# A change to a kernel

A Trainium2 kernel in raw Bass. Each change is traced through the code before it is run; then its result is given, and at the end why.

## The inputs

From the reference program:

~~~python
D_MODEL = 1024
BATCH = 1
SEQ = 256
DEPTH = 2
CHUNK = 64
Q_BLOCK = 128
P_DIM = 256
MLA_HEADS = 8
MLA_NOPE = 64
MLA_ROPE = 32
MLA_V = 64
Q_LORA = 256
KV_LORA = 256
ROPE_BASE = 10000.0
SB_HEADS = 8
SB_DIM = 64
FOX_HEADS = 16
FOX_DIM = 64
D_FF = ((-(-8 * D_MODEL // 3)) + 255) // 256 * 256
DEEPNORM_ALPHA = (2.0 * DEPTH) ** 0.25
DEEPNORM_BETA = (8.0 * DEPTH) ** -0.25
N_EVEN = (DEPTH + 1) // 2
N_ODD = DEPTH // 2
IN_A = Q_LORA + KV_LORA + MLA_ROPE
IN_B = 3 * SB_HEADS * SB_DIM
IN_C = 3 * FOX_HEADS * FOX_DIM + FOX_HEADS
MIX_A = MLA_HEADS * MLA_V + SB_HEADS * SB_DIM
MIX_C = FOX_HEADS * FOX_DIM
DEPTH_2 = 1
D_MIX = D_MODEL
RET_HEADS = 4
RET_DK = 128
RET_DV = 128
RET_CHUNK = 128
NSA_HEADS = 8
NSA_KV_GROUPS = 2
NSA_HPG = NSA_HEADS // NSA_KV_GROUPS
NSA_DH = 64
CMP_LEN = 32
CMP_STRIDE = 16
CMP_HID = 256
SEL_BLOCK = 64
SEL_TOPN = 16
WINDOW = 512
FORCED_SCORE = 1e9
ROPE_THETA = 10000.0
PEER_HEADS = 8
PEER_NKEYS = 128
PEER_TOPK = 16
PEER_DQ = 256
def setup_inputs(seed=0):
    out = dict(first_inputs(seed))
    for name, value in second_inputs(seed + 1).items():
        if name != "x":
            out[name + "_2"] = value
    return out
def setup_inputs(seed=0):
    import zlib
    import numpy as np
    out = dict(_drawn_inputs(seed))
    spreads = {}
    factors = {'a_q_norm': 8.0,
     'a_kv_norm': 8.0,
     'ple_b_gate': 8.0,
     'b_ada_2': 3.448,
     'g_norm_mix_2': 8.0,
     'pe_cmp_k_2': 8.0,
     'pe_cmp_v_2': 8.0,
     'w_cmp_k1_2': 3.569,
     'b_cmp_k1_2': 8.0,
     'w_cmp_k2_2': 3.546,
     'b_cmp_v1_2': 40.966,
     'g_norm_ffn_2': 7.647,
     'g_norm_final_2': 7.789}
    for name, (base, spread) in spreads.items():
        noise = np.random.default_rng([zlib.crc32(name.encode()), seed]).standard_normal(out[name].shape)
        drawn = base * np.exp(spread * noise) if base else spread * noise
        out[name] = __import__('jax').numpy.asarray(drawn.astype(out[name].dtype))
    for name, factor in factors.items():
        out[name] = (out[name] * factor).astype(out[name].dtype)
    return out
~~~

## The kernel

This version passes the check below. Parts that the changes do not touch are left out, as marked.

~~~python
from contextlib import ExitStack
import numpy as np
import concourse.bass as bass
from concourse import mybir
F32 = mybir.dt.float32
F32R = mybir.dt.float32r
U32 = mybir.dt.uint32
ALU = mybir.AluOpType
ACT = mybir.ActivationFunctionType
AX = mybir.AxisListType
ENG = mybir.EngineType
P = 128
S = 256
NT = S // P
D = 1024
KD = D // P
HALF = 512
F = 2816
KF = F // P
ALPHA = 4.0 ** 0.25
NH = 8
DH = 64
FOXH = 16
CHUNK = 64
NOPE, ROPE = 64, 32
QKD = NOPE + ROPE
RH, RDK = 4, 128
NCB = (S - 32) // 16 + 1
CMPH = 256
# ... lines 30 to 39 left out
KEEP = {}
# ... lines 41 to 57 left out
class Lane:
    def __init__(self, nc, engine, name):
        self.e, self.sem, self.n, self.seen = engine, nc.alloc_semaphore(f"{name}_done"), 0, {}
    def did(self, instruction):
        instruction.then_inc(self.sem, 1)
        self.n += 1
        return (self.sem, self.n)
    def wait(self, *results):
        for r in results:
            if r is None:
                continue
            sem, value = r
            if self.seen.get(id(sem), 0) < value:
                self.e.wait_ge(sem, value)
                self.seen[id(sem)] = value
def build(nc, a, out, dbg=None):
# ... lines 74 to 76 left out
    T, C, V, G = pe.e, act.e, dve.e, pool.e
    lanes = (pe, act, dve, pool)
    base = ExitStack()
    def barrier(who=lanes):
        for lane in who:
            lane.wait(*[(o.sem, o.n) for o in lanes if o.n], used_to_now())
    def release():
        barrier((act, dve, pool))
    def sb(stack, name, shape, dt=F32):
        return stack.enter_context(nc.sbuf_tensor(name, shape, dt))
    def load(engine, dst, src, name):
        sem = nc.alloc_semaphore(f"ld_{name}")
        engine.dma_start(dst, src).then_inc(sem, 16)
        return (sem, 16)
    bank = [base.enter_context(nc.psum_tensor(f"bank{i}", [P, HALF], F32))[:, :] for i in range(8)]
# ... lines 92 to 94 left out
    xh = sb(base, "xh", [P, KD, S], F32R)
    xl = sb(base, "xl", [P, KD, S], F32R)
# ... lines 97 to 103 left out
    ident = keep[:, slice(*KEEP["ident"])]
    iota = keep[:, slice(*KEEP["iota"])]
    ones = keep[:, slice(*KEEP["ones"])]
    def vcol(name, k=0, n=1):
        return vec[:, VEC[name][0] + k:VEC[name][0] + k + n]
# ... lines 109 to 114 left out
    def load_piece(slot, q):
        src = stream[bass.ds(q, 1)].rearrange("a p n -> (a p) n")
        sp.dma_start(ring[slot][:, :], src).then_inc(landed[slot], 16)
# ... lines 118 to 129 left out
    def split(q, i=None, low=V):
# ... lines 131 to 135 left out
        C.activation(wh[q % AHEAD][:, :], ring[slot][:, :], ACT.Copy).then_inc(s_high, 1)
        low.wait_ge(s_high, s + (q + 1))
        low.tensor_tensor(wl[q % AHEAD][:, :], ring[slot][:, :], wh[q % AHEAD][:, :],
                          ALU.subtract).then_inc(s_low, 1)
    def piece_ops(q, s, products):
        T.wait_ge(s_low, s + (q + 1))
        products(wh[q % AHEAD], wl[q % AHEAD]).then_inc(s_used, 1)
    def step(products, low=V):
# ... lines 144 to 150 left out
    def mm3(o, left, right, start, stop):
        T.matmul(o, left[0], right[0], start=start, stop=False, skip_group_check=True)
        T.matmul(o, left[0], right[1], start=False, stop=False, skip_group_check=True)
        return T.matmul(o, left[1], right[0], start=False, stop=stop, skip_group_check=True)
    operand = {"ready": []}
    def need_x(k):
        if operand["ready"]:
            pe.wait(operand["ready"][k // 2])
    def project(left, nk, dst, width=HALF):
        per = PIECE // width
        for k0 in range(0, nk, per):
            def products(h, l, k0=k0):
                for kk in range(min(per, nk - k0)):
                    k = k0 + kk
                    if left[0] is xh:
                        need_x(k)
                    for t in range(NT):
                        ts = slice(t * P, (t + 1) * P)
                        last = mm3(dst[t], (left[0][:, k, ts], left[1][:, k, ts]),
                                   (h[:, kk * width:(kk + 1) * width], l[:, kk * width:(kk + 1) * width]),
                                   k == 0, k == nk - 1)
                return last
            done = step(products)
        return done
    def feature_piece(dst, low=V):
        def products(h, l):
            for k in range(KD):
                need_x(k)
                last = mm3(dst, (h[:, k * P:(k + 1) * P], l[:, k * P:(k + 1) * P]),
# ... lines 180 to 190 stand in the diff
            C.dma_start(ada["tile"][n % 2][:, :], a["w_ada"][n]).then_inc(ada["sem"][n % 2], 16)
        if n >= 1:
            m = n - 1
            t = ada["tile"][m % 2]
            dve.wait((ada["sem"][m % 2], 16 * (m // 2 + 1)), ada["cond"])
            ada["done"].append(dve.did(V.tensor_tensor_reduce(
                out=t[:, :], in0=t[:, :], in1=ada["silu_c"][:, :], scale=1.0, scalar=0.0,
                op0=ALU.mult, op1=ALU.add, accum_out=mod[:, m:m + 1])))
        ada["next"] = n + 1
    def turn(src, dst_banks, ready):
        out = []
        for j in range(KD // 2):
            pe.wait(*ready[j])
            for kk in range(2):
                for t in range(NT):
                    k = 2 * j + kk
                    last = T.transpose(dst_banks[j][:, kk * S + t * P:kk * S + (t + 1) * P],
                                       src[:, t, k * P:(k + 1) * P], ident)
            out.append(pe.did(last))
# ... lines 210 to 238 stand in the diff
    uid = [0]
# ... lines 240 to 257 stand in the diff
        e = dve.did(V.tensor_scalar(var[:, :], mv[:, :, 1], 1e-5, None, ALU.add))
        r = rsqrt(rstd[:, :], var[:, :], e)
        dve.wait(r)
        normed = []
        nb = dve.did(V.scalar_tensor_tensor(nbias[:, :], mv[:, 0, 0:1], -1.0, rstd[:, 0:1], ALU.mult, ALU.mult))
        act.wait(nb)
        normed.append(act.did(C.activation(z[:, 0, :], z[:, 0, :], ACT.Identity, bias=nbias[:, 0:1], scale=rstd[:, 0:1])))
        normed.append(dve.did(V.tensor_scalar(z[:, 1, :], z[:, 1, :], mv[:, 1, 0:1], rstd[:, 1:2],
                                              ALU.subtract, ALU.mult)))
        turned = turn(z, bank[4:8], [normed] * 4)
        for t in range(NT):
            pool.wait(normed[t])
            m = pool.did(G.tensor_tensor(x[:, t, :], z[:, t, :], rows[0], ALU.mult))
            pool.wait(m)
            xd = pool.did(G.tensor_tensor(x[:, t, :], x[:, t, :], rows[1], ALU.add))
        lo = split_banks(bank[4:8], turned, lambda k: vcol(g, k), lambda k: vcol(b, k), tmp)
        return lo, xd
    def rope(dst, src, cos, sin, h, d, scope_tiles, ready, free=None):
# ... lines 276 to 282 left out
        dve.wait(*ready, free)
# ... lines 284 to 300 left out
    def deliver(j, b, done):
        src = b[:, :].rearrange("p (a t) -> p a t", a=2)
        act.wait(done)
        hi = act.did(C.activation(xh[:, 2 * j:2 * j + 2, :], src, ACT.Copy))
        dve.wait(hi)
        operand["ready"][j] = dve.did(V.tensor_tensor(xl[:, 2 * j:2 * j + 2, :], src, xh[:, 2 * j:2 * j + 2, :],
                                                      ALU.subtract))
    def softmax_heads(units, mask, scale, base, ready, before=(), own_banks=True):
        n = name("sm")
        scope = ExitStack()
# ... lines 311 to 314 left out
        sums = sb(scope, f"{n}_sum", [P, len(units), NT])
        rec = sb(scope, f"{n}_rec", [P, len(units), NT])
        masked, expd, normed, turned, moved, valued = {}, {}, {}, {}, {}, {}
        pe.wait(*ready)
        act.wait(*before)
        for st in range(len(units) + 3):
            u = st
            if u < len(units):
# ... lines 323 to 339 left out
                act.wait(mx, turned.get(u - 3))
                C.activation(pr[u % 3][:, 0:P], sc[u % 3][:, 0:P], ACT.Exp, bias=nm[:, u, 0:1],
                             accum_out=sums[:, u, 0:1])
                expd[u] = act.did(C.activation(pr[u % 3][:, P:384], sc[u % 3][:, P:384], ACT.Exp,
                                               bias=nm[:, u, 1:2], accum_out=sums[:, u, 1:2]))
# ... lines 345 to 359 left out
            if 0 <= u < len(units):
                b = bank[3 + u % 2]
                pe.wait(normed[u], moved.get(u - 2))
# ... lines 363 to 366 left out
                lane.wait(turned[u], valued.get(u - 2))
# ... lines 368 to 372 left out
            if 0 <= u < len(units):
# ... lines 374 to 376 left out
                if h % 4 == 0 and first and h >= 8:
                    pe.wait(operand["ready"][base // 2 + h // 4 - 2])
# ... lines 379 to 383 left out
    def pair_turn(dst, src, ready, banks, scale=1.0):
        done = {}
        for j in range(len(src) // 2):
            b = banks[j % len(banks)]
            pe.wait(*ready, done.get(j - len(banks)))
            for kk in range(2):
                for t in range(NT):
                    s = src[2 * j + kk](t)
                    last = T.transpose(b[0:s.shape[1], kk * S + t * P:kk * S + (t + 1) * P], s, ident)
            tr = pe.did(last)
            rows = s.shape[1]
            act.wait(tr)
            done[j] = act.did(C.activation(dst[0:rows, 2 * j:2 * j + 2, :],
                                           b[0:rows, :].rearrange("p (a t) -> p a t", a=2), ACT.Copy,
                                           scale=scale))
        return done[len(src) // 2 - 1]
    early = ExitStack()
    con = sb(early, "con", [P, EARLY["_size"]])
    def cst(nm_, lo=0, n=None):
# ... lines 403 to 405 left out
    rows = sb(layers, "rows", [P, 5, D])
    ada["tile"] = [sb(layers, f"ada{i}", [P, D]) for i in range(2)]
    ada["sem"] = [nc.alloc_semaphore(f"ada_landed{i}") for i in range(2)]
# ... lines 409 to 413 left out
    for j in range(KD // 2):
        js = slice(2 * j, 2 * j + 2)
        act.wait(ld_xt[j])
        hi = act.did(C.activation(xh[:, js, :], xt_f[:, js, :], ACT.Copy))
        dve.wait(hi)
        operand["ready"].append(dve.did(V.tensor_tensor(xl[:, js, :], xt_f[:, js, :], xh[:, js, :], ALU.subtract)))
# ... lines 420 to 423 left out
    def load_behind(used, dst, src, nm_):
        G.wait_ge(s_used, used)
        return load(G, dst, src, nm_)
    ld_con = load_behind(1, con[:, :], a["early"], "early")
    ld_x = load_behind(3, x[:, :, :], a["x_tm"], "x_tm")
    later = {}
    def debug(nm_, ap, ready):
        if dbg is not None and nm_ in dbg:
            sem = nc.alloc_semaphore(f"dbg_{nm_}")
            pool.wait(*ready)
# ... lines 434 to 448 stand in the diff
        va = sb(scope, "va", [P, NT, HALF])
        qT = sb(scope, "qa_T", [P, NH, S])
        kT = sb(scope, "ka_T", [P, NH, S])
        sqT = sb(scope, "sbq_T", [P, NH // 2, S])
        skT = sb(scope, "sbk_T", [P, NH // 2, S])
        outer2, scope = scope, ExitStack()
        cT = sb(scope, "c_t", [P, 4, S])
        ch = sb(scope, "c_h", [P, 4, S], F32R)
        cl = sb(scope, "c_l", [P, 4, S], F32R)
        cn = sb(scope, "c_n", [P, NT, HALF])
# ... lines 459 to 482 left out
        normed = []
# ... lines 484 to 489 left out
        krc = act.did(C.activation(kr_f[:, :], bank[2][0:ROPE, 0:S], ACT.Copy))
        for dst, b in ((sbq, bank[4:6]), (sbk, bank[6:8]), (sbv, bank[4:6])):
            if dst is sbv:
                pe.wait(q_out)
            y = project((xh, xl), KD, b)
            act.wait(y)
            for t in range(NT):
# ... lines 497 to 520 stand in the diff
        tk = pe.did(last)
        rd = None
        for t in range(NT):
            rd, _ = rope(kr_t[:, t:t + 1, :], bank[3][:, t * ROPE:(t + 1) * ROPE].rearrange("p (h d) -> p h d", h=1),
                         cst("cos_a", t * ROPE, ROPE), cst("sin_a", t * ROPE, ROPE), 1, ROPE, rt, [tk], rd)
        pool.wait(rd)
        for t in range(NT):
            kc = pool.did(G.tensor_copy(ka[:, t, :, NOPE:QKD], kr_t[:, t:t + 1, :].broadcast_to([P, NH, ROPE])))
        pe.wait(lo)
        y = project((ch[:, 0:2, :], cl[:, 0:2, :]), 2, bank[0:2])
# ... lines 531 to 536 stand in the diff
                         cst("cos_a", t * ROPE, ROPE), cst("sin_a", t * ROPE, ROPE), NH, ROPE, rt, [y], rd)
        pe.wait(sb_done, (act.sem, act.n))
        y = project((ch[:, 2:4, :], cl[:, 2:4, :]), 2, bank[6:8])
        act.wait(y)
        for t in range(NT):
            kn = act.did(C.activation(ka[:, t, :, 0:NOPE], bank[6 + t][:, :].rearrange("p (h d) -> p h d", h=NH), ACT.Copy))
        pe.wait(qn)
        y = project((ch[:, 2:4, :], cl[:, 2:4, :]), 2, bank[0:2])
# ... lines 545 to 547 left out
        barrier()
# ... lines 549 to 552 left out
        barrier()
        scope.close()
        scope = ExitStack()
# ... lines 556 to 562 left out
        pe.wait((act.sem, act.n), (dve.sem, dve.n), (pool.sem, pool.n))
        for h in range(NH):
# ... lines 565 to 568 left out
            zd = pe.did(T.matmul(b[:, S:384], skT[rs, h // 2, P:S], sqT[rs, h // 2, P:S], start=False,
                                 stop=False, skip_group_check=True))
            act.wait(zd)
# ... lines 572 to 577 left out
        for st in range(NH + 1):
# ... lines 579 to 604 left out
    def mixer_c():
        scope = ExitStack()
        qT = sb(scope, "foxq_T", [P, 8, S])
        kT = sb(scope, "foxk_T", [P, 8, S])
# ... lines 609 to 642 left out
        barrier()
        q1 = pair_turn(qT, [lambda t, m=m: qkv[0][:, t, m * P:(m + 1) * P] for m in range(8)], [], bank[0:4])
        k1 = pair_turn(kT, [lambda t, m=m: qkv[1][:, t, m * P:(m + 1) * P] for m in range(8)], [], bank[4:8])
        barrier()
        def heads_of(tile):
            return lambda h: tile[(h % 2) * DH:(h % 2 + 1) * DH, h // 2, :]
        q, k = heads_of(qT), heads_of(kT)
        new_operand()
        softmax_heads([(h, q(h), k(h), [qkv[2][:, s, h * DH:(h + 1) * DH] for s in range(2)],
# ... lines 652 to 658 stand in the diff
        hf = [sb(scope, f"h_full{layer}_{i}", [P, S]) for i in range(3)]
        s_silu = nc.alloc_semaphore(f"silu_done{layer}")
        s_gate = nc.alloc_semaphore(f"gate_steps{layer}")
        q0 = pos["q"]
        def tile(u, i):
            n3 = 0 if i is None else i * 3
# ... lines 665 to 667 left out
            for piece, g in ((0, ga), (1, gb)):
                if piece == 0:
                    if i is not None or u >= 3:
                        T.wait_ge(s_gate, 3 * n3 + 3 * (u - 3) + 1 if i is not None else 3 * (u - 3) + 1)
                def products(h, l, g=g):
                    for k in range(KD):
                        if i is None:
                            need_x(k)
                        last = mm3(g[:, 0:S], (h[:, k * P:(k + 1) * P], l[:, k * P:(k + 1) * P]),
                                   (xh[:, k, :], xl[:, k, :]), k == 0, k == KD - 1)
                    return last
                piece_ops(q + piece, s, products)
                split(q + piece + AHEAD, i)
                if piece == 0:
                    C.wait_ge(s_used, s + (q + 1))
                    if i is not None or u >= 3:
                        C.wait_ge(s_gate, 3 * n3 + 3 * (u - 3) + 1)
                    if i is None and u == 0:
                        act.wait(before)
                    C.activation(sg[u % 3][:, :], ga[:, 0:S], ACT.Silu).then_inc(s_silu, 1)
            V.wait_ge(s_used, s + (q + 2))
            if i is None and u == 0:
                dve.wait(before)
            V.wait_ge(s_silu, n3 + (u + 1))
            V.tensor_tensor(hf[u % 3][:, :], sg[u % 3][:, :], gb[:, 0:S], ALU.mult).then_inc(s_gate, 1)
            V.wait_ge(s_gate, 3 * n3 + (3 * u + 1))
            row = u if i is None else bass.ds(n3 + u, 1)
            hrow = hh[:, row, :] if i is None else hh[:, row, :].rearrange("p a t -> p (a t)")
            lrow = hl[:, row, :] if i is None else hl[:, row, :].rearrange("p a t -> p (a t)")
            V.tensor_copy(hrow, hf[u % 3][:, :]).then_inc(s_gate, 1)
            V.wait_ge(s_gate, 3 * n3 + (3 * u + 2))
            V.tensor_tensor(lrow, hf[u % 3][:, :], hrow, ALU.subtract).then_inc(s_gate, 1)
        for u in range(3):
            tile(u, None)
        with nc.Fori(1, KF // 3, engines=(ENG.PE, ENG.Activation, ENG.DVE)) as i:
            for u in range(3):
                tile(u, i)
# ... lines 705 to 722 stand in the diff
        pll = sb(scope, f"p_l{layer}", [P, 2, S], F32R)
        pool.wait((dve.sem, dve.n), (act.sem, act.n), (pe.sem, pe.n))
        return pf, phh, pll, load(G, pf[:, :, :], a["p_fm"][layer], f"p{layer}")
    def ple(scope, layer, last_layer, loaded, x_done):
        pf, phh, pll, ld = loaded
        u = sb(scope, f"ple_u{layer}", [P, NT, D])
        act.wait(ld)
        h = act.did(C.activation(phh[:, :, :], pf[:, :, :], ACT.Copy))
# ... lines 731 to 733 left out
        for g in range(2):
            y = project((xh, xl), KD, bank[2 * g:2 * g + 2])
            gs = slice(g * HALF, (g + 1) * HALF)
# ... lines 737 to 743 left out
        for g in range(2):
            y = project((phh, pll), 2, bank[4 + 2 * g:6 + 2 * g])
            gs = slice(g * HALF, (g + 1) * HALF)
# ... lines 747 to 751 left out
        if not last_layer:
            turned = turn(x, bank[0:4], [done[0:2], done[0:2], done[2:4], done[2:4]])
            done = [split_banks(bank[0:4], turned)]
        return done
    ada["next"] = None
    for layer, mixer in ((0, mixer_a), (1, mixer_c)):
        if layer == 1:
            pool.wait((dve.sem, dve.n))
            later["rows"] = load(G, rows[:, :, :], a["rows1"].unsqueeze(0).broadcast_to([P, 5, D]), "rows1")
# ... lines 761 to 786 stand in the diff
        ada_step()
    barrier()
    layers.close()
    mb = dve.did(V.tensor_tensor(mod[:, :], mod[:, :], vcol("b_ada", 0, 6 * KD), ALU.add))
    dve.wait(mb)
    V.scalar_tensor_tensor(gains[:, 0:KD], mod[:, KD:2 * KD], 1.0, vcol("g_mix", 0, KD), ALU.add, ALU.mult)
    gd = dve.did(V.scalar_tensor_tensor(gains[:, KD:2 * KD], mod[:, 4 * KD:5 * KD], 1.0, vcol("g_ffn", 0, KD),
                                        ALU.add, ALU.mult))
    dve.wait(gd)
    debug("mod", mod[:, :], [gd])
    def rms_operand(scope, which, x_done, banks):
# ... lines 798 to 802 left out
        tmp = sb(scope, f"{n}_tmp", [P, KD, S])
# ... lines 804 to 813 left out
        normed = [act.did(C.activation(sq[:, 0, :], x[:, 0, :], ACT.Copy, scale=rr[:, 0:1])),
                  dve.did(V.tensor_scalar(sq[:, 1, :], x[:, 1, :], rr[:, 1:2], None, ALU.mult))]
        turned = turn(sq, banks, [normed] * 4)
# ... lines 817 to 819 left out
    def row_of(row, dg, col):
        for k in range(KD):
            d_ = dve.did(V.tensor_scalar(dg[:, k, :], ident, mod[:, col + k:col + k + 1], None, ALU.mult))
        pe.wait(d_, (act.sem, act.n))
# ... lines 824 to 831 left out
    scope = ExitStack()
    rms_operand(scope, 0, [(dve.sem, dve.n)], bank[4:8])
    release()
    scope.close()
    scope = ExitStack()
# ... lines 837 to 839 left out
    inner = ExitStack()
    rtab = [sb(inner, f"rope_n{i}", [P, HALF]) for i in range(2)]
    rq = sb(inner, "rq", [P, NT, HALF])
    rk = sb(inner, "rk", [P, NT, HALF])
    rv = sb(inner, "rv", [P, NT, HALF])
    rg = sb(inner, "rg", [P, NT, HALF])
    nq = sb(inner, "nq", [P, NT, HALF])
    kdup = {n: sb(inner, f"kdup_{n}", [P, NT, 2, 2, DH]) for n in ("kc", "vc", "ks", "kw")}
    nvs = sb(inner, "nvs", [P, NT, P])
    nvw = sb(inner, "nvw", [P, NT, P])
    krot = sb(inner, "krot", [P, NT, 3, P])
    gt_f = sb(inner, "gate_f", [3 * NH, S])
    gt = sb(inner, "gate_t", [P, NT, 3 * NH])
# ... lines 853 to 858 stand in the diff
        pe.wait(freed.get(n - 3))
        y = project((xh, xl), KD, b)
        if n == 0:
            ga1, ga1_done = row_of(ga1_row, ga1_diag, 2 * KD)
        for t in range(NT):
            if kind in ("r", "n"):
                h, d = (RH, RDK) if kind == "r" else (NH, DH)
# ... lines 866 to 871 stand in the diff
    b = bank[4:6]
    pe.wait(freed[2])
    y = project((xh, xl), KD, b)
    for t in range(NT):
        rd, freed[5] = rope(krot[:, t, 0:2, :].rearrange("p a (g d) -> p (a g) d", g=2),
                            b[t][:, 0:256].rearrange("p (h d) -> p h d", h=4),
                            tab("cos_n", t, DH), tab("sin_n", t, DH), 4, DH, rtab, [y], rd)
        act.wait(freed[5])
        for dup in range(2):
            C.activation(kdup["vc"][:, t, :, dup, :], b[t][:, 256:384].rearrange("p (g d) -> p g d", g=2), ACT.Copy)
        vdone = act.did(C.activation(nvs[:, t, :], b[t][:, 384:512], ACT.Copy))
    b = [bank[0][:, 0:256], bank[1][:, 0:256]]
    pe.wait(freed[3])
    y = project((xh, xl), KD, b, 256)
    for t in range(NT):
        rd, freed[6] = rope(krot[:, t, 2:3, :].rearrange("p a (g d) -> p (a g) d", g=2),
                            b[t][:, 0:128].rearrange("p (h d) -> p h d", h=2),
                            tab("cos_n", t, DH), tab("sin_n", t, DH), 2, DH, rtab, [y], rd)
        act.wait(freed[6])
        vdone = act.did(C.activation(nvw[:, t, :], b[t][:, 128:256], ACT.Copy))
    pool.wait(rd)
    for i, n in enumerate(("kc", "ks", "kw")):
        for t in range(NT):
            for dup in range(2):
                kd = pool.did(G.tensor_copy(kdup[n][:, t, :, dup, :],
                                            krot[:, t, i, :].rearrange("p (g d) -> p g d", g=2)))
    pe.wait(vdone)
# ... lines 899 to 905 stand in the diff
    act.wait(td)
# ... lines 907 to 924 stand in the diff
        b = bank[h]
        T.matmul(b[:, 0:S], rkT[:, h, 0:P], rqT[:, h, :], start=True, stop=True, skip_group_check=True)
        z_ = pe.did(T.matmul(b[:, S:384], rkT[:, h, P:S], rqT[:, h, P:S], start=True, stop=True, skip_group_check=True))
        dve.wait(z_)
        taken[h] = dve.did(V.tensor_tensor(att[h][:, :], b[:, 0:384], cst("decay", h * 384, 384), ALU.mult))
    def retention_values():
        for h in range(RH):
            pe.wait(taken[h])
            done = pe.did(values(bank[5:7], h * RDK, RDK, att[h], [rv[:, s_, h * RDK:(h + 1) * RDK] for s_ in range(2)]))
        rst = sb(inner, "ret_st", [P, NT, RH, 6])
        rmv = sb(inner, "ret_mv", [P, NT, RH, 2])
        rvr = sb(inner, "ret_var", [P, NT * RH])
        rrs = sb(inner, "ret_rstd", [P, NT * RH])
        nh8 = sb(inner, "nh8", [P, NT * RH])
        n8 = dve.did(V.memset(nh8[:, :], -0.5))
        dve.wait(done)
        for t in range(NT):
            for h in range(RH):
                d_ = dve.did(V.bn_stats(rst[:, t, h, :], bank[5 + t][:, h * RDK:(h + 1) * RDK]))
        dve.wait(d_)
        for t in range(NT):
            for h in range(RH):
                d_ = dve.did(V.bn_aggr(rmv[:, t, h, :], rst[:, t, h, :]))
        dve.wait(d_)
        e = dve.did(V.tensor_scalar(rvr[:, :], rmv[:, :, :, 1].rearrange("p t h -> p (t h)"), 1e-6, None, ALU.add))
        pool.wait(e, n8)
        r = pool.did(G.tensor_tensor(rrs[:, :], rvr[:, :], nh8[:, :], ALU.pow))
        dve.wait(r)
        out = []
        for t in range(NT):
            for h in range(RH):
                hs = slice(h * RDK, (h + 1) * RDK)
                d_ = dve.did(V.tensor_scalar(mix[:, t, hs], bank[5 + t][:, hs], rmv[:, t, h, 0:1],
                                             rrs[:, t * RH + h:t * RH + h + 1], ALU.subtract, ALU.mult))
            dve.wait(d_)
            out.append(dve.did(V.tensor_tensor(mix[:, t, 0:HALF], mix[:, t, 0:HALF], rg[:, t, :], ALU.mult)))
        return out
    def retention_operand(gated):
        pe.wait(*gated)
# ... lines 964 to 972 left out
    shifted = sb(inner, "shifted", [P, 2, S])
    win = sb(inner, "win", [P, 16, 2, NCB])
    hid = sb(inner, "hid", [P, 2, 2, NCB])
    hidv = sb(inner, "hidv", [P, 2, 2, 4, 32])
    hrow = sb(inner, "hidden_rows", [2 * NCB, CMPH])
    kcT = sb(inner, "kcT", [P, 2, NCB])
    vblk = sb(inner, "vblk", [P, 2, 4, DH])
# ... lines 980 to 988 stand in the diff
        dve.wait(sh)
        for g in range(2):
            sv_ = shifted[:, g, :].rearrange("p (c w) -> p w c", w=16)
            for half in range(2):
# ... lines 993 to 1022 stand in the diff
            if n == "kc":
                last = act.did(C.activation(hid[:, m, :, :], src, ACT.Gelu_apprx_tanh, bias=vcol(bias, m)))
            else:
                for g in range(2):
                    hg = act.did(C.activation(hid[:, m, g, :], src[:, g, :], ACT.Gelu_apprx_tanh, bias=vcol(bias, m)))
                act.wait(hg)
                for g in range(2):
                    last = act.did(C.activation(hidv[:, m, g, :, 0:NCB],
# ... lines 1031 to 1039 left out
        else:
            for g in range(2):
                for m in range(2):
                    v_ = T.matmul(bank[7][:, 384 + g * DH:384 + (g + 1) * DH], hidv[:, m, g, :, :].rearrange("p a c -> p (a c)"),
                                  cmp2[:, m, P:P + DH], start=(m == 0), stop=(m == 1), skip_group_check=True)
            v_ = pe.did(v_)
            act.wait(v_, z1)
            for g in range(2):
                for hh_i in range(4):
# ... lines 1049 to 1057 stand in the diff
    cmx = sb(inner, "cmp_m", [P, NT, NH])
    csm = sb(inner, "cmp_sum", [P, NT, NH])
    pcT = sb(inner, "cmp_pT", [P, 2, S])
    gsc = sb(inner, "gate_scale", [P, NT, 3, NH])
    z2 = dve.did(V.memset(pc_[:, :, :, :], 0.0))
    pe.wait(*operand["ready"][0:2], kcd, vcd)
# ... lines 1064 to 1115 left out
    units = []
    for h in range(NH):
        rows_ = slice((h % 2) * DH, (h % 2 + 1) * DH)
        for branch, kn, vt in ((1, "ks", nvs), (2, "kw", nvw)):
            units.append((h, nqT[rows_, h // 2, :], kT[kn][rows_, h // 4, :],
                          [vt[:, s_, (h // 4) * DH:(h // 4 + 1) * DH] for s_ in range(2)], None,
# ... lines 1122 to 1132 stand in the diff
    release()
    debug("x2", x[:, :, :], [xd])
    scope.close()
    scope = ExitStack()
    ga2, ga2_done = row_of(ga2, sb(scope, "ga2_diag", [P, KD, P]), 5 * KD)
    rms_operand(scope, 1, [xd], bank[4:8])
    release()
# ... lines 1140 to 1168 left out
    for st in range(2 * PH + 1):
# ... lines 1170 to 1204 left out
    def down(q, s, u, n, first=False):
        if not first:
            T.wait_ge(s_gelu, n + (u - 2))
        def products(h, l):
            for k in range(KD):
                last = mm3(bank[4 + u % 3][:, 0:S], (h[:, k * P:(k + 1) * P], l[:, k * P:(k + 1) * P]),
                           (xh[:, k, :], xl[:, k, :]), k == 0, k == KD - 1)
            return last
# ... lines 1213 to 1240 left out
    for t in range(NT):
        v0 = V16[:, t, 0:2 * PH:2, :].unsqueeze(3).broadcast_to([P, PH, TOPK, TOPK])
        v1 = V16[:, t, 1:2 * PH:2, :].unsqueeze(2).broadcast_to([P, PH, TOPK, TOPK])
        dve.wait((dve.sem, dve.n))
# ... lines 1245 to 1268 left out
    for w in range(2):
        for t in range(NT):
            pos_ = ABf[:, w, t, :, :].rearrange("p h k -> p (h k)").unsqueeze(2).broadcast_to([P, PH * TOPK, TOPK])
            idx_ = I16f[:, t, w:2 * PH:2, :].unsqueeze(2).broadcast_to([P, PH, TOPK, TOPK])
            dve.wait((dve.sem, dve.n))
# ... lines 1274 to 1286 left out
    for n_, (src, ready) in enumerate(((IJ[:, 0], picked), (IJ[:, 1], picked), (Wt, wd))):
        pe.wait(ready)
# ... lines 1289 to 1296 left out
    scope = ExitStack()
# ... lines 1298 to 1310 left out
    def route_group(u, i):
# ... lines 1312 to 1322 left out
        G.tensor_tensor(o_j[:, :, :], iota.unsqueeze(1).broadcast_to([P, TB, NE]),
                        jT[:, toks].unsqueeze(2).broadcast_to([P, TB, NE]), ALU.subtract).then_inc(s_dj, 1)
# ... lines 1325 to 1327 left out
        C.activation(o_j[:, :, :], o_j[:, :, :], ACT.Relu, scale=-1.0, bias=1.0).then_inc(s_oj, 1)
# ... lines 1329 to 1336 left out
    def copy_group(u, i):
# ... lines 1338 to 1342 left out
        C.activation(WA[:, LEAD:NE, toks], by_tile[:, LEAD:NE, :], ACT.Copy).then_inc(s_wc, 1)
# ... lines 1344 to 1367 left out
    scope = ExitStack()
# ... lines 1369 to 1383 left out
    def parts(u, n, used, s):
# ... lines 1385 to 1388 left out
        V.tensor_tensor(wal[u % 3][:, :], tile_row(u, n), wah[u % 3][:, :], ALU.subtract).then_inc(s_parts, 1)
    def up(q, s, u, n):
        T.wait_ge(s_parts, n * 2 + (2 * u + 2))
        plain = isinstance(n, int)
        def products(h, l):
            for t in range(NT):
                ts = slice(t * P, (t + 1) * P)
                for g in range(2):
                    gs = slice(g * HALF, (g + 1) * HALF)
                    last = mm3(bank[2 * g + t][:, :], (wah[u % 3][:, ts], wal[u % 3][:, ts]), (h[:, gs], l[:, gs]),
                               plain and u == 0, plain and u == NE - 1)
            return last
# ... lines 1401 to 1443 left out
    barrier()
    scope.close()
    peer.close()
    scope = ExitStack()
# ... lines 1448 to 1452 left out
    for t in range(NT):
        for g in range(2):
            gs = slice(g * HALF, (g + 1) * HALF)
# ... lines 1456 to 1459 left out
        act.wait(xd)
# ... lines 1461 to 1484 left out
        both = lambda v: v.reshape(NT, P, d).transpose(1, 0, 2).reshape(P, NT * d)
# ... lines 1486 to 1497 left out
    cn, sn = rope_table(DH)
# ... lines 1499 to 1524 left out
    def ffn(l):
        return [between(eight_tiles(g["ffn_w1"][l]), eight_tiles(g["ffn_w3"][l])), one_tile(g["ffn_w2"][l]),
                two_tiles(g["ple_w_gate"][l]), two_tiles(g["ple_w_proj"][l])]
# ... lines 1528 to 1577 left out
~~~

## The check

Each version is built for the chip and then run in the instruction-level simulator with its race detector on. The run must end, and the outputs must be finite and agree with the reference within bounds. A version can fail by a data race, a semaphore race, a deadlock, NaN or inf, wrong values, a read of memory that it has not written, or a refusal by the build. The simulator fills memory that was never written with NaN and refuses most reads of bytes that still belong to an earlier tile. The race detector takes semaphore waits and drains, with what follows from them, as order. Queue order serves between TensorE's matmuls and transposes, except in the row-tile case below; on another engine it does not order a compute instruction's write after an earlier compute instruction's read, whatever the distance. It also counts as data races, when nothing orders them, two engines on one PSUM bank and 32-partition quadrant, reads included; two matmuls from different row tiles of one tiling mode into one bank and quadrant; and two Pool instructions in which different Q7 cores both read or both write the same 16 partitions, the cores being counted from each operand's start partition. A wait on an engine's compute instruction covers its earlier compute instructions. Most reads of SBUF or PSUM bytes last written under another tensor's name are refused, padding included.

## Change 1, to the kernel above

~~~diff
--- before.py
+++ after.py
@@ -180,11 +180,11 @@
                            (xh[:, k, :], xl[:, k, :]), k == 0, k == KD - 1)
             return last
         return step(products, low)
-    ada = {"next": None, "turn": 0}
+    ada = {"next": None, "turn": 0, "every": 2}
     def ada_step():
         n = ada["next"]
         ada["turn"] += 1
-        if n is None or n > 6 * KD or ada["turn"] % 2:
+        if n is None or n > 6 * KD or not ada["every"] or ada["turn"] % ada["every"]:
             return
         if n < 6 * KD:
             act.wait(ada["done"][n - 2] if n >= 2 else None)
@@ -210,29 +210,29 @@
         return out
     def split_banks(banks, turned, gain=None, bias=None, tmp=None):
         operand["ready"] = []
-        for j in range(len(banks)):
-            if gain is None:
-                act.wait(turned[j])
-                hi = act.did(C.activation(xh[:, 2 * j:2 * j + 2, :],
-                                          banks[j][:, :].rearrange("p (a t) -> p a t", a=2), ACT.Copy))
+        highs = []
+        for j in range(len(banks) + 1):
+            if j < len(banks):
+                if gain is None:
+                    act.wait(turned[j])
+                    src = banks[j][:, :].rearrange("p (a t) -> p a t", a=2)
+                else:
+                    k = 2 * j
+                    dve.wait(turned[j])
+                    g = dve.did(V.tensor_scalar(tmp[:, k, :], banks[j][:, 0:S], gain(k), bias(k), ALU.mult, ALU.add))
+                    act.wait(g)
+                    g = act.did(C.activation(tmp[:, k + 1, :], banks[j][:, S:2 * S], ACT.Identity, bias=bias(k + 1),
+                                             scale=gain(k + 1)))
+                    act.wait(g)
+                    src = tmp[:, k:k + 2, :]
+                highs.append((act.did(C.activation(xh[:, 2 * j:2 * j + 2, :], src, ACT.Copy)), src))
+            if j > 0:
+                i = j - 1
+                hi, src = highs[i]
                 dve.wait(hi)
-                lo = dve.did(V.tensor_tensor(xl[:, 2 * j:2 * j + 2, :],
-                                             banks[j][:, :].rearrange("p (a t) -> p a t", a=2),
-                                             xh[:, 2 * j:2 * j + 2, :], ALU.subtract))
-            else:
-                k = 2 * j
-                dve.wait(turned[j])
-                g = dve.did(V.tensor_scalar(tmp[:, k, :], banks[j][:, 0:S], gain(k), bias(k), ALU.mult, ALU.add))
-                act.wait(g)
-                g = act.did(C.activation(tmp[:, k + 1, :], banks[j][:, S:2 * S], ACT.Identity, bias=bias(k + 1),
-                                         scale=gain(k + 1)))
-                act.wait(g)
-                hi = act.did(C.activation(xh[:, 2 * j:2 * j + 2, :], tmp[:, 2 * j:2 * j + 2, :], ACT.Copy))
-                dve.wait(hi)
-                lo = dve.did(V.tensor_tensor(xl[:, 2 * j:2 * j + 2, :], tmp[:, 2 * j:2 * j + 2, :],
-                                             xh[:, 2 * j:2 * j + 2, :], ALU.subtract))
-            operand["ready"].append(lo)
-        return lo
+                operand["ready"].append(dve.did(V.tensor_tensor(xl[:, 2 * i:2 * i + 2, :], src, xh[:, 2 * i:2 * i + 2, :],
+                                                                ALU.subtract)))
+        return operand["ready"][-1]
     def rsqrt(dst, src, eps_added):
         pool.wait(eps_added)
         return pool.did(G.tensor_tensor(dst, src, nhalf[:, 0:src.shape[1]], ALU.pow))
@@ -240,18 +240,22 @@
     def name(s):
         uid[0] += 1
         return f"{s}_{uid[0]}"
-    def layer_norm_into_x(z, zdone, g, b, rows, scope):
-        st = sb(scope, name("ln_stats"), [P, NT, 2, 6])
+    def residual_and_stats(z, st, g, y, scale, banks):
+        dve.wait(y)
+        gs = slice(g * HALF, (g + 1) * HALF)
+        for t in range(NT):
+            m = dve.did(V.scalar_tensor_tensor(z[:, t, gs], x[:, t, gs], scale, banks[t][:, :], ALU.mult, ALU.add))
+        dve.wait(m)
+        for t in range(NT):
+            s = dve.did(V.bn_stats(st[:, t, g, :], z[:, t, gs]))
+        return s
+    def layer_norm_into_x(z, st, stats_done, g, b, rows, scope):
         mv = sb(scope, name("ln_mv"), [P, NT, 2])
         var = sb(scope, name("ln_var"), [P, NT])
         rstd = sb(scope, name("ln_rstd"), [P, NT])
         nbias = sb(scope, name("ln_nbias"), [P, 1])
         tmp = sb(scope, name("ln_tmp"), [P, KD, S])
-        dve.wait(*zdone)
-        for t in range(NT):
-            for c in range(2):
-                s = dve.did(V.bn_stats(st[:, t, c, :], z[:, t, c * HALF:(c + 1) * HALF]))
-        dve.wait(s)
+        dve.wait(stats_done)
         for t in range(NT):
             m = dve.did(V.bn_aggr(mv[:, t, :], st[:, t, :, :].rearrange("p c s -> p (c s)")))
         dve.wait(m)
@@ -434,15 +438,6 @@
             G.dma_start(dbg[nm_], ap).then_inc(sem, 16)
             for lane in lanes:
                 lane.wait((sem, 16))
-    def residual(z, y, scale):
-        out = []
-        for g in range(2):
-            dve.wait(y[g])
-            for t in range(NT):
-                gs = slice(g * HALF, (g + 1) * HALF)
-                out.append(dve.did(V.scalar_tensor_tensor(z[:, t, gs], x[:, t, gs], scale, bank[2 * g + t][:, :],
-                                                          ALU.mult, ALU.add)))
-        return out
     def mixer_a():
         scope = ExitStack()
         sbv = sb(scope, "sb_v", [P, NT, HALF])
@@ -497,24 +492,24 @@
                 c = act.did(C.activation(dst[:, t, :], b[t][:, :], ACT.Copy))
             if dst is sbq:
                 q_out = c
+                turned = []
+                for j in range(2):
+                    pe.wait(*normed)
+                    for kk in range(2):
+                        for t in range(NT):
+                            k = 2 * j + kk
+                            last = T.transpose(bank[j][:, kk * S + t * P:kk * S + (t + 1) * P],
+                                               cn[:, t, k * P:(k + 1) * P], ident)
+                    turned.append(pe.did(last))
+                for k in range(4):
+                    dve.wait(turned[k // 2])
+                    g = dve.did(V.tensor_scalar(cT[:, k, :], bank[k // 2][:, (k % 2) * S:(k % 2 + 1) * S],
+                                                vcol("qkv_norm", k), None, ALU.mult))
+                act.wait(g)
+                h = act.did(C.activation(ch[:, :, :], cT[:, :, :], ACT.Copy))
+                dve.wait(h)
+                lo = dve.did(V.tensor_tensor(cl[:, :, :], cT[:, :, :], ch[:, :, :], ALU.subtract))
         sb_done = c
-        turned = []
-        for j in range(2):
-            pe.wait(*normed)
-            for kk in range(2):
-                for t in range(NT):
-                    k = 2 * j + kk
-                    last = T.transpose(bank[j][:, kk * S + t * P:kk * S + (t + 1) * P],
-                                       cn[:, t, k * P:(k + 1) * P], ident)
-            turned.append(pe.did(last))
-        for k in range(4):
-            dve.wait(turned[k // 2])
-            g = dve.did(V.tensor_scalar(cT[:, k, :], bank[k // 2][:, (k % 2) * S:(k % 2 + 1) * S],
-                                        vcol("qkv_norm", k), None, ALU.mult))
-        act.wait(g)
-        h = act.did(C.activation(ch[:, :, :], cT[:, :, :], ACT.Copy))
-        dve.wait(h)
-        lo = dve.did(V.tensor_tensor(cl[:, :, :], cT[:, :, :], ch[:, :, :], ALU.subtract))
         pe.wait(krc)
         for t in range(NT):
             last = T.transpose(bank[3][:, t * ROPE:(t + 1) * ROPE], kr_f[:, t * P:(t + 1) * P], ident[0:ROPE, 0:ROPE])
@@ -531,6 +526,7 @@
         act.wait(y)
         for t in range(NT):
             qn = act.did(C.activation(qa[:, t, :, 0:NOPE], bank[t][:, :].rearrange("p (h d) -> p h d", h=NH), ACT.Copy))
+        pe.wait(sb_done)
         y = project((ch[:, 0:2, :], cl[:, 0:2, :]), 2, [bank[4][:, 0:256], bank[5][:, 0:256]], 256)
         for t in range(NT):
             rd, _ = rope(qa[:, t, :, NOPE:QKD], bank[4 + t][:, 0:256].rearrange("p (h d) -> p h d", h=NH),
@@ -652,7 +648,7 @@
                         (ident[0:FOXH, h:h + 1].broadcast_to([FOXH, P]), fcum[:, :]), None, True, True)
                        for h in range(FOXH)], cst("causal"), DH ** -0.5, 0, [q1, k1, cum])
         scope.close()
-    def ffn(z, scope, layer, before):
+    def ffn(z, st, scope, layer, before):
         hh = sb(scope, f"h_high{layer}", [P, KF, S], F32R)
         hl = sb(scope, f"h_low{layer}", [P, KF, S], F32R)
         sg = [sb(scope, f"silu{layer}_{i}", [P, S]) for i in range(3)]
@@ -705,18 +701,19 @@
         for u in range(3 * (KF // 3), KF):
             tile(u, None)
         pos["q"] = q0 + 2 * KF
-        pe.wait((s_gate, 3 * KF))
+        sums = [bank[6], bank[7], bank[1], bank[4]]
         for k in range(KF):
             def products(h, l, k=k):
+                pe.wait((s_gate, 3 * max(k + 1, KF - 2)))
                 for t in range(NT):
                     ts = slice(t * P, (t + 1) * P)
                     for g in range(2):
                         gs = slice(g * HALF, (g + 1) * HALF)
-                        last = mm3(bank[2 * g + t][:, :], (hh[:, k, ts], hl[:, k, ts]), (h[:, gs], l[:, gs]),
+                        last = mm3(sums[2 * g + t][:, :], (hh[:, k, ts], hl[:, k, ts]), (h[:, gs], l[:, gs]),
                                    k == 0, k == KF - 1)
                 return last
             y = step(products)
-        return residual(z, [y, y], ALPHA)
+        return [residual_and_stats(z, st, g, y, ALPHA, sums[2 * g:2 * g + 2]) for g in range(2)][1]
     def ple_load(scope, layer):
         pf = sb(scope, f"p_f{layer}", [P, 2, S])
         phh = sb(scope, f"p_h{layer}", [P, 2, S], F32R)
@@ -761,26 +758,32 @@
         scope = ExitStack()
         mixer()
         z = sb(scope, f"z_mix{layer}", [P, NT, D])
-        y = [project((xh, xl), KD, bank[2 * g:2 * g + 2]) for g in range(2)]
+        st = sb(scope, f"stats_mix{layer}", [P, NT, 2, 6])
         dve.wait(ld_x)
-        zd = residual(z, y, ALPHA)
+        for g in range(2):
+            y = project((xh, xl), KD, bank[2 * g:2 * g + 2])
+            sd = residual_and_stats(z, st, g, y, ALPHA, bank[2 * g:2 * g + 2])
         pool.wait(later["rows"])
         dve.wait(later["rows"])
-        lo, xd = layer_norm_into_x(z, zd, f"ln1_g{layer}", f"ln1_b{layer}", (rows[:, 0, :], rows[:, 1, :]), scope)
+        lo, xd = layer_norm_into_x(z, st, sd, f"ln1_g{layer}", f"ln1_b{layer}", (rows[:, 0, :], rows[:, 1, :]), scope)
         debug(f"ln1_{layer}", x[:, :, :], [xd])
         scope.close()
         if layer == 0:
             ada["next"] = 0
             act.wait(later["c"])
             ada["cond"] = act.did(C.activation(ada["silu_c"][:, :], ada["silu_c"][:, :], ACT.Silu))
+        ada["every"] = 2
         scope = ExitStack()
         z = sb(scope, f"z{layer}", [P, NT, D])
+        st = sb(scope, f"stats{layer}", [P, NT, 2, 6])
         ple_operand = ple_load(scope, layer)
-        zd = ffn(z, scope, layer, xd)
-        lo, xd = layer_norm_into_x(z, zd, f"ln2_g{layer}", f"ln2_b{layer}", (rows[:, 2, :], rows[:, 3, :]), scope)
+        sd = ffn(z, st, scope, layer, xd)
+        lo, xd = layer_norm_into_x(z, st, sd, f"ln2_g{layer}", f"ln2_b{layer}", (rows[:, 2, :], rows[:, 3, :]), scope)
         debug(f"ln2_{layer}", x[:, :, :], [xd])
+        ada["every"] = 0
         done = ple(scope, layer, layer == 1, ple_operand, xd)
-        barrier()
+        release()
+        ada["every"] = 1
         debug(f"ple_{layer}", x[:, :, :], done)
         scope.close()
     while ada["next"] <= 6 * KD:
@@ -853,6 +856,7 @@
     def tab(nm_, t, d):
         return cst(nm_, t * d, d)
     freed = {}
+    rotated = {}
     rd = None
     for n, (dst, kind) in enumerate(((rq, "r"), (rk, "r"), (rv, None), (rg, "silu"), (nq, "n"))):
         b = bank[2 * (n % 3):2 * (n % 3) + 2]
@@ -866,6 +870,7 @@
                 rd, freed[n] = rope(dst[:, t, :].rearrange("p (h d) -> p h d", h=h),
                                     b[t][:, :].rearrange("p (h d) -> p h d", h=h),
                                     tab(f"cos_{kind}", t, d), tab(f"sin_{kind}", t, d), h, d, rtab, [y], rd)
+                rotated[n] = rd
             else:
                 act.wait(y)
                 freed[n] = act.did(C.activation(dst[:, t, :], b[t][:, :], ACT.Silu if kind else ACT.Copy))
@@ -899,7 +904,14 @@
     y = feature_piece(bank[7][:, 0:S])
     act.wait(y)
     s = act.did(C.activation(gt_f[:, :], bank[7][0:3 * NH, 0:S], ACT.Sigmoid))
-    barrier()
+    rqT = sb(inner, "rqT", [P, RH, S])
+    rkT = sb(inner, "rkT", [P, RH, S])
+    nqT = sb(inner, "nqT", [P, NH // 2, S])
+    kT = {n: sb(inner, f"kT_{n}", [P, 2, S]) for n in kdup}
+    pt1 = pair_turn(rqT, [lambda t, m=m: rq[:, t, m * P:(m + 1) * P] for m in range(4)], [rotated[0], freed[4]], bank[2:4])
+    pt2 = pair_turn(rkT, [lambda t, m=m: rk[:, t, m * P:(m + 1) * P] for m in range(4)], [rotated[1], vdone], bank[4:6])
+    pt3 = pair_turn(nqT, [lambda t, m=m: nq[:, t, m * P:(m + 1) * P] for m in range(4)], [rotated[4], pt1], bank[2:4])
+    pe.wait(s)
     for t in range(NT):
         last = T.transpose(bank[7][:, t * 32:t * 32 + 3 * NH], gt_f[:, t * P:(t + 1) * P], ident[0:3 * NH, 0:3 * NH])
     td = pe.did(last)
@@ -907,18 +919,10 @@
     for t in range(NT):
         gd = act.did(C.activation(gt[:, t, :].rearrange("p (b h) -> p b h", b=3),
                                   bank[7][:, t * 32:t * 32 + 3 * NH].rearrange("p (h b) -> p b h", b=3), ACT.Copy))
-    rqT = sb(inner, "rqT", [P, RH, S])
-    rkT = sb(inner, "rkT", [P, RH, S])
-    nqT = sb(inner, "nqT", [P, NH // 2, S])
-    kT = {n: sb(inner, f"kT_{n}", [P, 2, S]) for n in kdup}
-    pair_turn(rqT, [lambda t, m=m: rq[:, t, m * P:(m + 1) * P] for m in range(4)], [], bank[0:2])
-    pair_turn(rkT, [lambda t, m=m: rk[:, t, m * P:(m + 1) * P] for m in range(4)], [], bank[2:4])
-    pair_turn(nqT, [lambda t, m=m: nq[:, t, m * P:(m + 1) * P] for m in range(4)], [], bank[4:6])
-    barrier()
-    for i, n in enumerate(kdup):
-        pair_turn(kT[n], [lambda t, g=g, n=n: kdup[n][:, t, g, :, :].rearrange("p a d -> p (a d)") for g in range(2)],
-                  [], [bank[i]])
-    barrier()
+    for n, b in zip(("vc", "kc", "ks", "kw"), (bank[0], bank[1], bank[4], bank[5])):
+        kTd = pair_turn(kT[n], [lambda t, g=g, n=n: kdup[n][:, t, g, :, :].rearrange("p a d -> p (a d)") for g in range(2)],
+                        [vdone, freed[6], pt2] if n == "vc" else [kd], [b])
+    pe.wait(kTd, pt3)
     att = [sb(inner, f"ret_w{h}", [P, 384]) for h in range(RH)]
     taken = {}
     for h in range(RH):
@@ -980,9 +984,9 @@
     z0 = dve.did(V.memset(hidv[:, :, :, :, :], 0.0))
     z1 = dve.did(V.memset(vblk[:, :, :, :], 0.0))
     new_operand()
-    for n, pe_name, bias in (("kc", "pe_k", "b_cmp_k"), ("vc", "pe_v", "b_cmp_v")):
-        act.wait((pe.sem, pe.n), (dve.sem, dve.n))
-        V.wait_ge(act.sem, act.n)
+    whole, whole_l, wins_done = {}, {}, {}
+    for n, pe_name in (("kc", "pe_k"), ("vc", "pe_v")):
+        dve.wait((act.sem, act.n))
         V.tensor_copy(shifted[0:DH, :, :], kT[n][0:DH, :, :])
         V.memset(shifted[DH:P, :, S - 1:S], 0.0)
         sh = dve.did(V.tensor_copy(shifted[DH:P, :, 0:S - 1], kT[n][DH:P, :, 1:S]))
@@ -993,30 +997,33 @@
                 w_ = dve.did(V.tensor_tensor(
                     win[:, 8 * half:8 * half + 8, g, :], sv_[:, 0:16:2, half:half + NCB],
                     vcol(pe_name, 8 * half, 8).unsqueeze(2).broadcast_to([P, 8, NCB]), ALU.add))
-        pe.wait(w_, (act.sem, act.n))
-        whole = sb(inner, f"win_h_{n}", [P, 16, 2, NCB], F32R)
-        whole_l = sb(inner, f"win_l_{n}", [P, 16, 2, NCB], F32R)
+        whole[n] = sb(inner, f"win_h_{n}", [P, 16, 2, NCB], F32R)
+        whole_l[n] = sb(inner, f"win_l_{n}", [P, 16, 2, NCB], F32R)
         act.wait(w_)
-        hh_ = act.did(C.activation(whole[:, :, :, :], win[:, :, :, :], ACT.Copy))
+        hh_ = act.did(C.activation(whole[n][:, :, :, :], win[:, :, :, :], ACT.Copy))
         dve.wait(hh_)
-        ll_ = dve.did(V.tensor_tensor(whole_l[:, :, :, :], win[:, :, :, :], whole[:, :, :, :], ALU.subtract))
-        pe.wait(ll_)
+        wins_done[n] = dve.did(V.tensor_tensor(whole_l[n][:, :, :, :], win[:, :, :, :], whole[n][:, :, :, :], ALU.subtract))
+    for n, bias in (("kc", "b_cmp_k"), ("vc", "b_cmp_v")):
+        pe.wait(wins_done[n])
+        hidden = bank[7 if n == "kc" else 0]
         for k0 in range(0, 16, 4):
-            def products(h, l, k0=k0):
+            def products(h, l, k0=k0, n=n, hidden=hidden):
                 for kk in range(4):
                     k = k0 + kk
                     cs = slice(kk * CMPH, (kk + 1) * CMPH)
-                    last = mm3(bank[7][0:2 * NCB, 0:CMPH], (whole[:, k, :, :].rearrange("p g c -> p (g c)"),
-                                                            whole_l[:, k, :, :].rearrange("p g c -> p (g c)")),
+                    last = mm3(hidden[0:2 * NCB, 0:CMPH], (whole[n][:, k, :, :].rearrange("p g c -> p (g c)"),
+                                                            whole_l[n][:, k, :, :].rearrange("p g c -> p (g c)")),
                                (h[:, cs], l[:, cs]), k == 0, k == 15)
                 return last
             y = step(products)
         act.wait(y)
-        hb = act.did(C.activation(hrow[:, :], bank[7][0:2 * NCB, 0:CMPH], ACT.Copy))
+        hb = act.did(C.activation(hrow[:, :], hidden[0:2 * NCB, 0:CMPH], ACT.Copy))
         pe.wait(hb)
         for m in range(2):
             last = T.transpose(bank[7][:, S + m * 32:S + m * 32 + 2 * NCB], hrow[:, m * P:(m + 1) * P], ident[0:2 * NCB, 0:2 * NCB])
         y = pe.did(last)
+        if n == "kc":
+            gated = retention_values()
         act.wait(y, z0, ld_cmp2)
         for m in range(2):
             src = bank[7][:, S + m * 32:S + m * 32 + 2 * NCB].rearrange("p (g c) -> p g c", g=2)
@@ -1049,9 +1056,7 @@
                     r0 = 32 * hh_i
                     vcd = act.did(C.activation(vblk[r0:r0 + 32, g, hh_i, :], bank[7][r0:r0 + 32, 384 + g * DH:384 + (g + 1) * DH],
                                                ACT.Copy))
-        if n == "kc":
-            gated = retention_values()
-        else:
+        if n == "vc":
             retention_operand(gated)
     sc_ = sb(inner, "cmp_s", [P, NT, NH, NCB])
     pc_ = sb(inner, "cmp_p", [P, NT, NH, 32])
@@ -1122,11 +1127,11 @@
                           gt[:, :, branch * NH + h], False, branch == 2))
     softmax_heads(units, cst("causal"), DH ** -0.5, 4, [], own_banks=False)
     inner.close()
-    y = [project((xh, xl), KD, bank[2 * g:2 * g + 2]) for g in range(2)]
     for g in range(2):
         gs = slice(g * HALF, (g + 1) * HALF)
-        for t in range(NT):
-            dve.wait(y[g], ga1_done)
+        y = project((xh, xl), KD, bank[2 * g:2 * g + 2])
+        for t in range(NT):
+            dve.wait(y, ga1_done)
             d_ = dve.did(V.tensor_tensor(mix[:, t, gs], bank[2 * g + t][:, :], ga1[:, gs], ALU.mult))
             dve.wait(d_)
             xd = dve.did(V.tensor_tensor(x[:, t, gs], x[:, t, gs], mix[:, t, gs], ALU.add))
~~~

### Trace

**Step 1. Inventory, in diff order.**
- `ada`: new key `every`; the rate of `ada_step` becomes variable (tiles `ada0/1`, `mod`).
- `split_banks`: pipelined by one; `xh` of pair j is issued before `xl` of pair j-1.
- `residual_and_stats` replaces `residual`; `st` moves to the callers; `layer_norm_into_x` takes `stats_done`.
- `mixer_a`: the `cn` transposes (banks 0, 1) and `ch`/`cl` move in after `sbq`; `pe.wait(sb_done)` is added.
- `ffn`: sums in banks 6, 7, 1, 4; the gate wait is per k.
- Layer loop: projections interleave with residuals; `barrier()` after `ple` becomes `release()`; `every` is 2, 0, 1.
- Second block: `rotated`; three barriers become explicit waits; banks for `pair_turn` change.
- Compression: both windows are built first; `vc` hidden sums go to bank 0; `retention_values` moves earlier.
- Output projection is interleaved per g.

**Step 2. `ada_step`.** With `every` 0, `not ada["every"]` returns before the modulo. Could `while ada["next"] <= 6 * KD` spin? `ada["every"] = 1` follows each `ple`, so every call advances. At n=0 tile 0 is loaded; at n=1 tile 1, and m=0 is reduced after sem 16. At n=2 `act.wait(ada["done"][0])` precedes the reload of tile 0. At n=48 only m=47 is reduced, then next is 49. Two loads in flight use two semaphores.

**Step 3. `split_banks`.** Without gain: at j=0 ACT reads bank 0 of the list; at j=1 ACT reads bank 1, then DVE waits for `hi` of 0 and reads bank 0; at j=4 only DVE reads bank 3. Can ACT and DVE meet on one bank? DVE reads bank i only after `dve.wait(hi)` for it, and ACT has moved to another bank. With gain, DVE reads the left half, ACT waits `g` and reads the right half, and the sources are then `tmp[:, k:k + 2]`, distinct for each j. Four entries land in `ready`, as `need_x` expects.

**Step 4. Stats.** For g=0 DVE writes z for t=0, 1, waits for the last `m`, and runs `bn_stats`; g=1 fills `st[:, t, 1, :]`. The returned `s` is the larger DVE count, so `dve.wait(stats_done)` covers all four. `ld_x` is waited for before the first read of x. Both callers allocate `st`, and all six values of each group are written before `bn_aggr`.

**Step 5. `mixer_a`.** Banks 0 and 1 are rewritten after `pe.wait(*normed)`. `lo` comes from DVE after its reads of those banks, and `pe.wait(lo)` precedes the projection into 0:2. But `lo` no longer follows the ACT copies of `sbv` out of banks 4:6. The added `pe.wait(sb_done)` stands before the projection into 4:6, and banks 6:8 keep their own wait. Lines 484 to 489, which fill `cn`, are left out; `normed` is still the wait for it.

**Step 6. `ffn`.** KF=22: tiles 0 to 2 are plain, the loop covers 3 to 20, and 21 is plain. At k=0 the wait is 3*max(1, 20)=60, so tiles 0 to 19 are finished. At k=19 it is 60, at k=20 it is 63, at k=21 it is 66. Row k of `hh`/`hl` is complete at 3(k+1), which each wait meets. Tiles 20 and 21 (residues 2 and 0) may still read their banks. Do those include 1 or 4? The assignment of `ga`, `gb` is left out (665 to 667). If it is bank[r] and bank[3+r], residue 1 holds exactly 1 and 4 and its last tile, 19, is finished at 60. A paired layout 2r, 2r+1 would collide; the printed lines do not fix it. The odd choice of 1 and 4 fits the first layout only.
For g=0 the residual takes `sums[0:2]` = 6, 7; for g=1 it takes 1, 4. This matches `sums[2 * g + t]`. The following turn into 4:8 waits for `normed`, later on DVE than these reads.

**Step 7. `release()` after `ple`.** In layer 0 the turn fills banks 0 to 3 and `split_banks` reads them. PE is no longer held. A first `project` of `mixer_c` into banks 0:2 would wait only for `ready[0]` at k=0, yet write bank 1 at t=1, while pair 1 may still be read there. A `feature_piece` first, a first target in 4:8, or a wait on hidden lines closes this. Lines 609 to 642 are left out, so this stays an open risk. SBUF reuse is covered, because PE writes no SBUF and the other three engines wait. In layer 1 a full `barrier()` follows.

**Step 8. Transposes without barriers.** `pt1`: `rq` by `rotated[0]`, banks 2:4 by `freed[4]`. `pt2`: `rk` by `rotated[1]`; banks 4:6 were read by rope (`freed[5]`, which ACT waited for) and ACT, all before `vdone`. `pt3`: `pt1` frees 2:4 and `rotated[4]` gives `nq`. Bank 7 is rewritten after `pe.wait(s)`. For `vc`, bank 0 is covered by `vdone` and `freed[6]`; for `kc`, bank 1 is under the same PE waits and `kd` gives the Pool copies; `ks`, `kw` use banks 4, 5 after `pt2`. `pe.wait(kTd, pt3)` covers every ACT read, `gd` included, before the scores into banks 0 to 3. `rv` and `rg`, from ACT, are thereby ordered too.

**Step 9. Windows.** Second trip: `shifted` is overwritten after DVE reads of the first. Queue order is not enough, but the first trip's `dve.wait(hh_)` follows `act.wait(w_)`. `win` was last read by the `whole_l` subtraction, with no wait at the loop's top; `dve.wait(sh)` in the second trip waits on a later DVE count, so that read is finished before `win` is written. `whole[n]` is written by ACT and `whole_l[n]` by DVE before `wins_done[n]`.

**Step 10. Hidden rows and retention.** `kc` uses bank 7 after `gd`. `retention_values` waits `taken[0..3]` and uses 5, 6; bank 5's ACT reader precedes `kTd`. Bank 0 for `vc`: DVE's read is `taken[0]`, already waited for. `hrow` is rewritten after `act.wait(y)` from later PE work. Transposes for `vc` into bank 7 follow `pe.wait(hb)`, which covers earlier ACT reads. Whether any `kc` reader of bank 7 is DVE lies in lines left out (1031 to 1039).

**Step 11. Output loop.** DVE reads banks 0, 1 while PE fills 2, 3. `mix` has no remaining reader, and each add into x waits for `d_`.

**Step 12. Weighing.** No printed line gives a certain fault. The riskiest new accesses are the first PE write in `mixer_c` after `release()` (a possible PSUM race) and `ffn`'s early use of banks 1 and 4, held by `pe.wait((s_gate, 3 * max(k + 1, KF - 2)))`. The waits added elsewhere match the removed ones closely. The forecast is a pass, with a data race as the main alternative.

Verdict before the run: it passes the check (chance of passing: 66 in 100).

### Result

The version passed the check.

## Why change 1 passed

A near version failed with a data race:

~~~text
PsumBankConflict: PSUM bank conflict (core 0): Activation READ(bank7) and the earlier PE WRITE(bank7) both use PSUM bank 7, partitions 0-31, and nothing orders them: the earlier instruction is PE instruction #4578 and engine Activation is only synchronized with PE instructions through #4558.
Prior Instruction I-6600 :  PE Matmult out=[dt.float32@bank7_set:[[512, 30], [1, 256]]] in=[dt.float32r@wl0_set+512:[[1024, 128], [1, 256]], dt.float32r@win_h_vc_set+180:[[480, 128], [1, 30]]] start_tensor_calc=False stop_tensor_calc=False tile_size=(128, 32) tile_position=(0, 0) 
[cut]
~~~

From that version to this one:

~~~diff
--- before.py
+++ after.py
@@ -1006,10 +1006,11 @@
     for n, bias in (("kc", "b_cmp_k"), ("vc", "b_cmp_v")):
         pe.wait(wins_done[n])
+        hidden = bank[7 if n == "kc" else 0]
         for k0 in range(0, 16, 4):
-            def products(h, l, k0=k0, n=n):
+            def products(h, l, k0=k0, n=n, hidden=hidden):
                 for kk in range(4):
                     k = k0 + kk
                     cs = slice(kk * CMPH, (kk + 1) * CMPH)
-                    last = mm3(bank[7][0:2 * NCB, 0:CMPH], (whole[n][:, k, :, :].rearrange("p g c -> p (g c)"),
+                    last = mm3(hidden[0:2 * NCB, 0:CMPH], (whole[n][:, k, :, :].rearrange("p g c -> p (g c)"),
                                                             whole_l[n][:, k, :, :].rearrange("p g c -> p (g c)")),
                                (h[:, cs], l[:, cs]), k == 0, k == 15)
@@ -1017,5 +1018,5 @@
             y = step(products)
         act.wait(y)
-        hb = act.did(C.activation(hrow[:, :], bank[7][0:2 * NCB, 0:CMPH], ACT.Copy))
+        hb = act.did(C.activation(hrow[:, :], hidden[0:2 * NCB, 0:CMPH], ACT.Copy))
         pe.wait(hb)
         for m in range(2):
~~~

The easiest place to break is the start of the `vc` sums. The diff builds both windows first and deletes `pe.wait(w_, (act.sem, act.n))`, which had held PE behind ACT in each trip. What remains, `pe.wait(wins_done[n])`, names a DVE result that for `vc` is issued ahead of the `kc` sums in the code and does not depend on them. It therefore orders nothing after ACT's `kc` reads of bank 7.

The near version kept the `vc` sums in `bank[7]`. Its message names an Activation read of bank 7 and PE #4578, whose operand is `win_h_vc_set`, with Activation synchronized with PE only through #4558. The read is likely the one closing the `kc` trip, in left-out lines. The rule comes from the message and from the PSUM page of the Trainium skill: two engines on one bank and quadrant need an order, reads included.

Here `hidden = bank[7 if n == "kc" else 0]` moves the `vc` sums away. Bank 0's score was read by DVE under `taken[0]`, and PE waited for it in `retention_values()`, which is called in the `kc` trip. PE returns to bank 7 only with the transposes after `pe.wait(hb)`. `hb` is a later ACT result, so it covers ACT's earlier reads of bank 7.

On a chip. No chip run of this version is shown, and a pass in the simulator leaves that open.

The trace in hindsight. Step 10 decided it: it closes bank 0 with `taken[0]` and the transposes into bank 7 with `pe.wait(hb)`. It never says that the `vc` sums themselves would have raced in bank 7, and step 12 ranks other places as riskiest. No step's conclusion is found false. One detail of step 10 is inexact: the last ACT reader of bank 5 does not precede `kTd` but is `kTd` itself, the copy for `kw`, and `pe.wait(kTd, pt3)` covers it all the same. Step 6 guessed the `ga`/`gb` layout and step 7 rested on the hidden start of `mixer_c`. Step 5 relied on the hidden `normed` lines, and step 10 left open a DVE reader of bank 7. The pass settles these for this version in the simulator: no unordered access was found there. It does not show which layout or hidden wait does it.

To carry over. When a loop is split so that a producer's result exists early, check whether the wait on it still orders the consumer's first PSUM write after the previous trip's reads of that bank by another engine.
